# A change to a kernel

A Trainium2 kernel in raw Bass. Each change is traced through the code before it is run; then its result is given, and at the end why.

## The inputs

From the reference program:

~~~python
D_MODEL = 1024
BATCH = 1
SEQ = 256
DEPTH = 2
EPS = 1e-6
GLA_HEADS = 4
GLA_DK = 128
GLA_DV = 256
GLA_GATE_RANK = 16
GLA_GATE_TAU = 16.0
GLA_CHUNK = 64
GLA_PROJ = GLA_HEADS * (2 * GLA_DK + 2 * GLA_DV) + GLA_GATE_RANK
SWA_HEADS = 16
SWA_KV_HEADS = 4
SWA_GROUP = SWA_HEADS // SWA_KV_HEADS
SWA_HEAD_DIM = 64
SWA_WINDOW = 128
SWA_BLOCK = 128
ROT_DIM = SWA_HEAD_DIM // 4
ROPE_THETA = 500000.0
PEER_HEADS = 8
PEER_N_KEYS = 128
PEER_EXPERTS = PEER_N_KEYS * PEER_N_KEYS
PEER_TOPK = 16
PEER_QDIM = 256
PEER_BLOCK = 128
CHUNK = 64
Q_BLOCK = 128
D_FF = 4 * D_MODEL
A_HEADS = 4
A_DQK = 128
A_DV = D_MODEL // A_HEADS
B_HEADS = 8
B_NOPE = 128
B_ROPE = 64
B_VDIM = D_MODEL // B_HEADS
B_QLORA = 384
B_KVLORA = 256
ROPE_THETA_2 = 10000.0
N_A = DEPTH // 2
N_B = DEPTH - N_A
A_PROJ = A_HEADS * (2 * A_DQK + A_DV) + D_MODEL + 2 * A_HEADS
_drawn_inputs = setup_inputs
def setup_inputs(seed=0):
    out = dict(first_inputs(seed))
    for name, value in second_inputs(seed + 1).items():
        if name != "x":
            out[name + "_2"] = value
    return out
def setup_inputs(seed=0):
    import zlib
    import numpy as np
    out = dict(_drawn_inputs(seed))
    spreads = {}
    factors = {'norm_g': 3.314,
     'gla_b_g2': 4.359,
     'gla_norm_g': 7.062,
     'kv_mod_b': 6.407,
     'kv_norm_g': 8.0,
     'swa_sinks': 8.0,
     'mod_b_2': 2.682,
     'norm_g_2': 3.094,
     'a_head_norm_2': 8.0,
     'b_q_norm_2': 8.0,
     'kv_mod_b_2': 8.0,
     'kv_norm_2': 8.0,
     'kv_lora_norm_2': 8.0}
    for name, (base, spread) in spreads.items():
        noise = np.random.default_rng([zlib.crc32(name.encode()), seed]).standard_normal(out[name].shape)
        drawn = base * np.exp(spread * noise) if base else spread * noise
        out[name] = __import__('jax').numpy.asarray(drawn.astype(out[name].dtype))
    for name, factor in factors.items():
        out[name] = (out[name] * factor).astype(out[name].dtype)
    return out
~~~

## The kernel

This version passes the check below. Parts that the changes do not touch are left out, as marked.

~~~python
from contextlib import ExitStack
import numpy as np
import concourse.bass as bass
from concourse import mybir
from concourse.alu_op_type import AluOpType as ALU
ACT = mybir.ActivationFunctionType
AX = mybir.AxisListType.X
F32 = mybir.dt.float32
I32 = mybir.dt.int32
U32 = mybir.dt.uint32
F32R = mybir.dt.float32r
BF16 = mybir.dt.bfloat16
P = 128
D = 1024
DC = D // P
SEQ = 256
# ... lines 17 to 19 left out
RING = 2
# ... lines 21 to 24 left out
CHUNK = 64
SWA_H, SWA_KV, SWA_D = 16, 4, 64
# ... lines 27 to 29 left out
LORA_Q, LORA_KV, NOPE, ROPE, MLA_H = 384, 256, 128, 64, 8
FF = 4096
# ... lines 32 to 39 left out
START = {}
# ... lines 41 to 43 left out
    START[_name] = N_SLABS
# ... lines 45 to 50 left out
TILES = 128
TILE0 = {}
# ... lines 53 to 55 left out
        TILE0[_name] = _at
        _at += 2 * _n
STRIPS = 28
FIRST_STRIPS = 6
LOOP_STRIPS = 6
MOD1 = [0, 6]
# ... lines 62 to 64 left out
SH1, SC1, G1, SH2, SC2, G2 = range(6)
V_STRIPS = [[6, 7, 8, 12, 13, 9], [14, 15, 16, 17, 18, 22]]
SIDE_STRIPS = {"swa": [10, 11], "ml": [19, 20, 21, 26, 27], "mla": [23, 24, 25]}
ORDER = (list(range(FIRST_STRIPS)) + V_STRIPS[0] + SIDE_STRIPS["swa"] + V_STRIPS[1] + SIDE_STRIPS["ml"]
         + SIDE_STRIPS["mla"])
assert sorted(ORDER) == list(range(STRIPS))
PLACE = [ORDER.index(n) for n in range(STRIPS)]
# ... lines 72 to 74 left out
N_COLS = 0
# ... lines 76 to 91 left out
def build(nc, io, marks):
    new_marks = {}
    with ExitStack() as ctx:
        def sb(name, shape, dt=F32):
            return ctx.enter_context(nc.sbuf_tensor(name, shape, dt))
        def sem(name):
# ... lines 98 to 106 stand in the diff
        cols = sb("cols", [P, N_COLS])
        rows = sb("rows", [P, N_ROWS_KEPT])
        subk = sb("subk", [P, 2, 2, KEYS])
        w_gates = sb("w_gates", [P, DC, 8])
        modc = sb("modc", [P, STRIPS, 8])
        c_act = sb("c_act", [P, 16])
        scale_c = sb("scale_c", [P, 8])
# ... lines 114 to 116 left out
        zeros = sb("zeros", [P, P])
        iota = sb("iota", [P, P])
        band = sb("band", [P, 2 * P])
        after = sb("after", [P, 2 * P])
# ... lines 121 to 124 left out
        ps = ctx.enter_context(nc.psum_tensor("ps", [P, 8, BANK], F32))
# ... lines 126 to 128 left out
        split_hi = sb("split_hi", [P, 2, D], F32R)
        split_lo = sb("split_lo", [P, 2, D], F32R)
        with ExitStack() as scope:
# ... lines 132 to 139 stand in the diff
        gate_lo = sb("gate_lo", [P, 2, SEQ], F32R)
# ... lines 141 to 160 left out
        yT = common.take(DC, SEQ)
        LAYER = common.at
        kept = gate[:, LAYER:LAYER + NT * D].rearrange("p (a b) -> p a b", a=NT)
        vector_steps, scalar_steps, tensor_steps, gpsimd_steps = (
# ... lines 165 to 177 stand in the diff
        first_mod_used = sem("first_mod_used")
        mod_landed = [sem("mod_landed0"), sem("mod_landed1")]
        mod_used = sem("mod_used")
        strip_added = sem("strip_added")
        strip_summed = sem("strip_summed")
        strip_stored = sem("strip_stored")
        u_drained, u_copied, u_added = sem("u_drained"), sem("u_copied"), sem("u_added")
        hot_rows, hot_cols = sem("hot_rows"), sem("hot_cols")
        hot_equal = sem("hot_equal")
        mlp_drained, mlp_squared, hid_made = sem("mlp_drained"), sem("mlp_squared"), sem("hid_made")
        hid_hi_made = sem("hid_hi_made")
        routes_full = sem("routes_full")
        out_written = sem("out_written")
# ... lines 191 to 193 left out
            def step(self, mark=None):
                self.n += 1
                if mark:
                    new_marks[mark] = (self.key, self.n)
                return 1
            def wait_ge(self, semaphore, value):
                if self.seen.get(id(semaphore), 0) < value:
                    self.seen[id(semaphore)] = value
                    self.eng.wait_ge(semaphore, value)
        def when(mark):
            key, value = marks.get(mark, ("V", 1))
            return sems[key], value
# ... lines 206 to 217 left out
        ang = G0.take(NT, 40)
# ... lines 219 to 234 stand in the diff
        def first_mod_loads(eng, strips):
            for s in strips:
                for k in range(DC):
                    if s:
                        eng.wait_ge(first_mod_used, (s - 1) * DC + k + 1)
                    eng.dma_start(first_mod[:, k, :], io["mod"][s * DC + k]).then_inc(first_mod_landed[s >= 2][k], 16)
        def first_mod_vector(v, strips):
            v.wait_ge(*when("c_act"))
            for s in strips:
                acc = first_acc[:, s % 2, :]
                if s >= 2:
                    v.wait_ge(*when(f"first_strip{s - 2}.sum"))
                for k in range(DC):
                    v.eng.wait_ge(first_mod_landed[s >= 2][k], 16 * (s + 1 - 2 * (s >= 2)))
                    w = first_mod[:, k, :]
                    if k == 0:
                        ins = nc.vector.tensor_scalar(acc, w, c_act[:, 0:1], None, ALU.mult)
                    else:
                        v.eng.wait_ge(first_mod_used, s * DC + k)
                        ins = nc.vector.scalar_tensor_tensor(out=acc, in0=w, scalar=c_act[:, k:k + 1], in1=acc,
                                                             op0=ALU.mult, op1=ALU.add)
                    ins.then_inc(first_mod_used, 1)
        def first_mod_store(v, strips, bank):
            v.wait_ge(*when(f"first_strip{strips[1]}.sum"))
            for n, s in enumerate(strips):
                nc.vector.tensor_tensor(modc[:, s, :], ps_reg(bank, 8 * n, 8),
                                        cols[:, COLS["mod_b"] + 8 * s:COLS["mod_b"] + 8 * s + 8], ALU.add) \
                    .then_inc(vector_steps, v.step(f"first_strip{s}"))
        def strip_sum_tensor(acc, bank, at=0):
# ... lines 264 to 267 left out
        def first_mod_tensor(t, strips, bank):
            for mark in free[bank]:
                t.wait_ge(*when(mark))
            for n, s in enumerate(strips):
                t.eng.wait_ge(first_mod_used, (s + 1) * DC)
                strip_sum_tensor(first_acc[:, s % 2, :], bank, 8 * n) \
                    .then_inc(tensor_steps, t.step(f"first_strip{s}.sum"))
            free[bank] = [f"first_strip{strips[1]}"]
# ... lines 276 to 374 left out
        def stats_scalar(a, name, after, src=None, n=D, parts=NT):
# ... lines 376 to 390 left out
        def std_scalar(a, name, parts=NT):
            a.wait_ge(*when(f"{name}.var"))
            nc.scalar.activation(stat[:, 32:32 + parts], stat[:, 16:16 + parts], ACT.Sqrt) \
                .then_inc(scalar_steps, a.step(f"{name}.std"))
        def norm_scalar(a, name, after):
            stats_scalar(a, name, after)
            std_scalar(a, name)
# ... lines 398 to 411 stand in the diff
                if c % 2 == 0:
                    for mark in free[b]:
                        t.wait_ge(*when(mark))
                for i in range(NT):
                    for mark in ready(i, c):
# ... lines 417 to 422 left out
        def turned_vector(v, name, dst, mul=None, add=None, bank=0, chunks=DC, out=None):
            for c in range(chunks):
                v.wait_ge(*when(f"{name}.turned{c // 2}"))
                src = ps[:, bank + c // 2, (c % 2) * SEQ:(c % 2 + 1) * SEQ]
                if mul is None:
                    ins = nc.vector.tensor_copy(dst[:, c, :], src)
                elif add is None:
                    ins = nc.vector.tensor_scalar(dst[:, c, :], src, mul(c), None, ALU.mult)
                else:
                    ins = nc.vector.tensor_scalar(dst[:, c, :], src, mul(c), add(c), ALU.mult, ALU.add)
                ins.then_inc(vector_steps, v.step(f"{out or name}.T{c}"))
# ... lines 434 to 439 left out
        def gemm_T(t, name, weights, blocks, chunks, src, ready, bank=0, nbanks=4):
            per = min(blocks, 4 if chunks == 3 else SLAB // (chunks * P))
            for b in range(blocks):
                s = START[weights] + b // per
                w = slab(t, s) if b % per == 0 else ring[:, s % RING, :]
                bk = bank + (b // 2) % nbanks
# ... lines 446 to 460 left out
        def gemm_M(t, name, weights, chunks, per, width, src, ready, bank=0):
# ... lines 462 to 485 left out
        def residual_vector(v, name, ready, bank=0, scale=None, returned=0):
# ... lines 487 to 662 left out
        def gla_scalar(a):
            for g in range(4):
                a.wait_ge(*when(f"gla_qk.full{g}"))
                dst = (q if g < 2 else k)[:, 2 * (g % 2):2 * (g % 2) + 2, :].rearrange("p a b -> p (a b)")
# ... lines 667 to 695 left out
            for i in range(NT):
                for g in range(2):
                    bk = 2 * i + g
# ... lines 699 to 706 left out
        def gla_vector(v):
# ... lines 708 to 760 left out
            for n in range(NCH - 1):
                bk = 4 + 2 * (n % 2)
# ... lines 763 to 824 left out
        assert B.at <= 4224
# ... lines 826 to 839 stand in the diff
            ins.then_inc(lo_free, 1)
        def parts_sum_vector(dst, bank):
            src = ps[:, bank:bank + 2, :].rearrange("p a (q n) -> p a n q", q=2)
            return nc.vector.tensor_reduce(dst.rearrange("p (a n) -> p a n", a=2), src, AX, ALU.add)
        def split_gemm_T(t, name, weights, blocks, parts):
            for b in range(blocks):
                tile = TILE0[weights] + b
                bk = b % 4
# ... lines 848 to 857 stand in the diff
        def peer_score_tensor(t, l):
            split_gemm_T(t, f"pq{l}", f"peer_q{l}", 2 * PEER_H, h_parts)
            for i in range(NT):
                for g in range(2 * PEER_H):
                    bk = 4 + (4 * i + g // 4) % 4
# ... lines 863 to 868 left out
                    if g % 4 == 3:
                        ins.then_inc(tensor_steps, t.step(f"sc{l}.full{i}{g // 4}"))
# ... lines 871 to 875 left out
            def u_slab(i, j):
                t.eng.wait_ge(u_drained, i * 8 + (l * 68 + j + 1))
                for e in range(2):
                    tile = first_tile + 2 * j + e
                    out = ps[:, j % 4, e * SEQ:(e + 1) * SEQ]
                    t.eng.wait_ge(hi_made, i * 16 + (tile + 1))
                    for part in (hT_hi, hT_lo):
# ... lines 883 to 889 stand in the diff
                        if c == 0:
                            ins.then_inc(hi_free, 1)
                    ins.then_inc(lo_free, 1)
            with t.eng.Fori(0, 3) as i:
# ... lines 894 to 900 left out
            def routed(i):
                for j in range(8):
                    routes_group_tensor(t, i * 8 + (2 * l * GROUPS + j - GROUPS), j % 2)
                    t.eng.wait_ge(u_added, i * 8 + (l * 32 + j - 31))
                    if j == 1:
                        t.eng.wait_ge(u_drained, l * 68 + 36)
# ... lines 907 to 913 stand in the diff
            t.seen.clear()
# ... lines 915 to 917 left out
        def split_hi_scalar(a, name, i, j, e, per=4):
            tile = TILE0[name] + 2 * j + e
            s = START[name] + j
            slot = s % RING
            if name in ("v0", "v1"):
                a.eng.wait_ge(lo_free, i * (2 * per) + (tile + 1))
                nc.scalar.activation(gate_hi[:, e, :], at(gate, i, 2 * per * SEQ, (2 * j + e) * SEQ, SEQ), ACT.Copy)
# ... lines 925 to 941 stand in the diff
            v.eng.wait_ge(hi_made, i * 16 + (tile + 1))
            v.eng.wait_ge(lo_free, i * 16 + (tile + 1))
            if name in ("v0", "v1"):
# ... lines 945 to 958 stand in the diff
                    if g < 7:
                        split_hi_scalar(a, f"peer_q{l}", 0, g + 1, e)
            for i in range(NT):
                for g in range(4):
                    a.wait_ge(*when(f"sc{l}.full{i}{g}"))
                    nc.scalar.activation(scores[:, i, 4 * g:4 * g + 4, :].rearrange("p a b -> p (a b)"),
                                         ps[:, 4 + g, :], ACT.Copy).then_inc(scalar_steps, a.step(f"sc{l}.out{i}{g}"))
            for j in range(4):
                nc.scalar.activation(stat[:, 60 + j:61 + j], zeros[:, 0:1], ACT.Copy).then_inc(u_drained, 1)
            def drain(i, j):
                a.eng.wait_ge(lo_free, i * 16 + (TILE0[f"u{l}"] + 2 * j + 4))
# ... lines 970 to 990 left out
            def step(i, first=False):
                for j in range(8):
                    for e in range(2):
                        split_hi_scalar(a, f"u{l}", i, j, e, 8)
                    if j:
                        drain(i, j - 1)
                    elif not first:
                        drain(i - 1, 7)
                    if j == 4 and isinstance(i, int) and i == 3:
                        a.wait_ge(*when(f"chosen{l}"))
                        w = e_sel[:, 2, :, :].rearrange("p a b -> p (a b)")
                        nc.scalar.activation(w, w, ACT.Exp).then_inc(scalar_steps, a.step(f"weights{l}.exp"))
# ... lines 1003 to 1022 left out
            nc.vector.max_index(idx[:, 8:16], vals[:, 8:16], left).then_inc(vector_steps, v.step())
# ... lines 1024 to 1030 stand in the diff
                parts_sum_vector(peer_qT[:, 2 * g:2 * g + 2, :].rearrange("p a b -> p (a b)"), 2 * (g % 2)) \
                    .then_inc(vector_steps, v.step(f"pq{l}.out{g}"))
            for i in range(NT):
                for g in range(4):
                    v.wait_ge(*when(f"sc{l}.out{i}{g}"))
# ... lines 1036 to 1140 left out
        def routes_merge_vector(v, p, i, j):
            v.eng.wait_ge(routes_full, i * 8 + (p * GROUPS + j + 1))
            gv = gate[:, :].rearrange("p (n t) -> p n t", t=SEQ)[:, (p % 2) * HALF:(p % 2 + 1) * HALF, :]
            if isinstance(i, int):
                dst = gv[:, :, 64 * i + 8 * j:64 * i + 8 * j + 8]
            else:
                dst = gv[:, :, bass.ds(i * 64 + 8 * j, 8)]
            nc.vector.tensor_tensor(dst, dst, ps[:, 5 + j % 2, :].rearrange("p (t n) -> p n t", t=8),
                                    ALU.mult).then_inc(banks_free, 1)
        STRIP_CHUNKS = [[0], [1], [2], [3, 4], [5], [6], [7], []]
        def routed_slab_vector(v, name, l, i, j, first, with_strip=False):
            odd = name[0] == "v"
# ... lines 1153 to 1159 stand in the diff
                v.eng.wait_ge(u_drained, (l + 1) * 68 if odd else l * 68 + 4 + 32)
            if not odd and not (first and j == 0):
# ... lines 1162 to 1164 left out
            elif not first:
# ... lines 1166 to 1168 left out
        def u_sum_vector(v, l, i, j):
# ... lines 1170 to 1172 left out
            nc.vector.tensor_tensor(u, u, ps[:, bank:bank + 2, SEQ:2 * SEQ], ALU.add).then_inc(u_added, 1)
# ... lines 1174 to 1204 left out
        def routes_group_tensor(t, n_group, r):
# ... lines 1206 to 1208 left out
            for n in range(8):
                for m in range(W_PARTS):
                    ins = nc.tensor.matmul(ps[:, 5 + r % 2, n * HALF:(n + 1) * HALF], hot_c[r % 2][:, n, :],
# ... lines 1212 to 1228 stand in the diff
                        tile = first_tile + 2 * j + e
                        t.eng.wait_ge(hi_made, i * 16 + (tile + 1))
                        for w, g in ((split_hi, gate_hi), (split_hi, gate_lo), (split_lo, gate_hi)):
# ... lines 1232 to 1238 stand in the diff
                                                           w[:, e, nb * BANK:(nb + 1) * BANK],
                                                           start=False, stop=True, skip_group_check=True)
                                    if n == 0 and nb == 0 and w is split_lo:
                                        ins.then_inc(hi_free, 1)
                        ins.then_inc(lo_free, 1)
# ... lines 1244 to 1290 left out
        def copy_scalar(a, name, dsts, bank, func=ACT.Copy, width=BANK):
# ... lines 1292 to 1318 left out
        def scores_tensor(t, at_, products, ready):
            for mark in ready:
                t.wait_ge(*when(mark))
            for i in range(NT):
                for g in range(at_.groups[i]):
                    bk = at_.bank["s", i, g]
# ... lines 1325 to 1334 left out
        def values_tensor(t, at_, values):
            nm = at_.name
            for i in range(NT):
                for g in range(at_.groups[i]):
                    bk = at_.bank["t", i, g]
# ... lines 1340 to 1349 left out
                for b in range(2):
                    bk = at_.bank["o", i, b]
# ... lines 1352 to 1362 left out
        def softmax_vector(v, at_, dst, scale, mask, sinks=None):
# ... lines 1364 to 1503 left out
        def post_scalar(a, name, bank=0):
# ... lines 1505 to 1511 left out
        def post_vector(v, name, gain, g, row_bank, bank=0):
# ... lines 1513 to 1701 left out
        MLP_STEPS = FF // P // 8
        def mlp_tensor(t, l):
# ... lines 1704 to 1707 left out
            for c in range(DC):
                t.wait_ge(*when(f"m2_{l}.hi{c}"))
                t.wait_ge(*when(f"m2_{l}.lo{c}"))
            with t.eng.Fori(0, MLP_STEPS) as i:
                for j in range(4):
                    t.eng.wait_ge(mlp_drained, i * 4 + (l * 20 + j + 3))
# ... lines 1714 to 1720 stand in the diff
                    t.wait_ge(*when(mark))
# ... lines 1722 to 1724 left out
            def step(i, first):
                for j in range(4):
                    t.eng.wait_ge(hid_made, i * 4 + (l * 16 + j + 1))
                    for e in range(2):
                        tile = TILE0[f"ffn2_{l}"] + 2 * j + e
                        c0 = 2 * j + e
# ... lines 1731 to 1737 stand in the diff
                                    ins = nc.tensor.matmul(ps[:, 4 + 2 * nb + n, :], src,
                                                           w[:, e, nb * BANK:(nb + 1) * BANK],
                                                           start=(first and c0 == 0 and h is hid_hi and w is split_hi),
                                                           stop=True, skip_group_check=True)
                                    if w is split_lo and nb == 0 and n == 0:
                                        ins.then_inc(hi_free, 1)
                        ins.then_inc(lo_free, 1)
# ... lines 1745 to 1749 left out
        def mlp_scalar(a, l, after_):
# ... lines 1751 to 1757 left out
            def hid_hi_scalar(i, j):
                a.eng.wait_ge(mlp_squared, i * 4 + (l * 16 + j + 1))
                hi = hid_hi[:, bass.ds(i * 8 + 2 * j, 2), :].rearrange("p a b -> p (a b)")
                nc.scalar.activation(hi, hid[:, j, :], ACT.Copy).then_inc(hid_hi_made, 1)
            def step(i, first):
                for j in range(4):
                    for e in range(2):
                        split_hi_scalar(a, f"ffn1_{l}", i, j, e)
                    if j:
                        hid_hi_scalar(i, j - 1)
                    elif not first:
                        hid_hi_scalar(i - 1, 3)
            step(0, True)
            with a.eng.Fori(1, MLP_STEPS) as i:
                step(i, False)
            hid_hi_scalar(MLP_STEPS - 1, 3)
            with a.eng.Fori(0, MLP_STEPS) as i:
                for j in range(4):
                    for e in range(2):
# ... lines 1777 to 1782 stand in the diff
            norm_vector(v, f"m2_{l}", col("norm2", 4 * l + 2), MOD2[l] + SC2, MOD2[l] + SH2)
            for c in range(DC):
                v.wait_ge(*when(f"m2_{l}.hi{c}"))
                nc.vector.tensor_tensor(mlp_lo[:, c, :], hT[:, c, :], mlp_hi[:, c, :].bitcast(F32), ALU.subtract) \
                    .then_inc(vector_steps, v.step(f"m2_{l}.lo{c}"))
# ... lines 1788 to 1790 left out
            def square(i, j):
                h = hid[:, j, :]
                v.eng.wait_ge(lo_free, i * 8 + (TILE0[f"ffn1_{l}"] + 2 * j + 4))
                parts_sum_vector(h, 2 * (j % 2)).then_inc(mlp_drained, 1)
                v.eng.wait_ge(mlp_drained, i * 4 + (l * 20 + j + 5))
                nc.vector.scalar_tensor_tensor(out=h, in0=h, scalar=0.0, in1=h, op0=ALU.max, op1=ALU.mult) \
                    .then_inc(mlp_squared, 1)
            def low(i, j):
                hi, lo = (part[:, bass.ds(i * 8 + 2 * j, 2), :].rearrange("p a b -> p (a b)")
# ... lines 1800 to 1817 stand in the diff
        kvT2 = M_.take(DC, SEQ)
# ... lines 1819 to 1833 left out
        def mla_tensor(t):
# ... lines 1835 to 1845 left out
            def products(h, i, kt):
                lo = ROPE * (h // 4)
# ... lines 1848 to 1915 left out
            norm_tensor(t, "n2_1")
# ... lines 1917 to 1923 left out
        def later_scalar(a):
# ... lines 1925 to 1931 left out
            mla_scalar(a)
# ... lines 1933 to 1939 stand in the diff
            last_norm_vector(v)
            mlstm_vector(v)
# ... lines 1942 to 1944 left out
        block = ctx.enter_context(nc.Block())
# ... lines 1946 to 1951 stand in the diff
                if spans and tiles is None and spans[-1][2] is None:
                    spans[-1] = (spans[-1][0], START[name] + n, None)
                else:
                    spans.append((START[name], START[name] + n, tiles))
# ... lines 1956 to 1962 stand in the diff
                    for e in range(2):
                        if k:
                            before, _, tiles_before = spans[k - 1]
                            sp.wait_ge(*used_up(before, tiles_before, s - RING - before, e))
                        sp.dma_start(ring[:, s % RING, halves[e]], io["stream"][s, :, halves[e]]) \
                            .then_inc(slab_landed[s % RING][e], 16)
                with sp.Fori(1, (end - a) // RING) as i:
                    for j in range(RING):
                        for e in range(2):
                            sp.wait_ge(*used_up(a, tiles, i * RING + (j - RING), e))
                            sp.dma_start(ring[:, (a + j) % RING, halves[e]],
                                         io["stream"][bass.ds(i * RING + (a + j), 1), :, halves[e]]
                                         .rearrange("a p n -> (a p) n")).then_inc(slab_landed[(a + j) % RING][e], 16)
                for s in range(a + (end - a) // RING * RING, end):
                    for e in range(2):
                        sp.wait_ge(*used_up(a, tiles, s - RING - a, e))
                        sp.dma_start(ring[:, s % RING, halves[e]], io["stream"][s, :, halves[e]]) \
                            .then_inc(slab_landed[s % RING][e], 16)
            key, n = marks.get("x.final", ("V", 1))
            sp.wait_ge(sems[key], n)
            sp.dma_start(io["out"], x[:, :, :]).then_inc(out_written, 16)
            sp.wait_ge(out_written, 16)
        @block.gpsimd
        def _(pool):
            g = Steps(pool, "G")
            constants_gpsimd(g)
            first_mod_loads(pool, range(2, FIRST_STRIPS))
            for free_at_first in (hi_free, lo_free, banks_free, u_added):
                pool.sem_inc(free_at_first, 2)
            for l in range(2):
# ... lines 1993 to 2000 stand in the diff
                pool.dma_start(kept, io["x_kept"]).then_inc(x_back, 16)
                g.wait_ge(*when(f"peer{l}.full"))
                side_loads_gpsimd(g, ("swa", "ml")[l])
# ... lines 2004 to 2018 stand in the diff
            peer_out_scalar(a, 0)
            later_scalar(a)
        @block.vector
# ... lines 2022 to 2034 stand in the diff
            later_vector(v)
            v.wait_ge(vector_steps, v.n)
            nc.vector.tensor_copy(stat[:, 0:1], stat[:, 0:1]).then_inc(vector_steps, v.step("x.final"))
        @block.tensor
# ... lines 2039 to 2046 stand in the diff
            peer_out_tensor(t, 0)
            later_tensor(t)
    return new_marks
def pack(inputs):
# ... lines 2051 to 2072 left out
    parts = {
# ... lines 2074 to 2120 left out
def kernel(**inputs):
# ... lines 2122 to 2125 left out
    for _ in range(2):
        nc = bacc.Bacc("TRN2", target_bir_lowering=False, num_devices=1)
        io = {name: nc.dram_tensor(f"in_{name}", a.shape, mybir.dt.from_np(a.dtype), kind="ExternalInput").ap()
              for name, a in arrays.items()}
        io["out"] = nc.dram_tensor("out_x", (P, NT, D), F32, kind="ExternalOutput").ap()
        io["x_kept"] = nc.dram_tensor("x_kept", (P, NT, D), F32, kind="Internal").ap()
# ... lines 2132 to 2135 left out
~~~

## The check

Each version is built for the chip and then run in the instruction-level simulator with its race detector on. The run must end, and the outputs must be finite and agree with the reference within bounds. A version can fail by a data race, a semaphore race, a deadlock, NaN or inf, wrong values, a read of memory that it has not written, or a refusal by the build. The simulator fills memory that was never written with NaN and refuses most reads of bytes that still belong to an earlier tile.

## Change 1, to the kernel above

~~~diff
--- before.py
+++ after.py
@@ -98,9 +98,9 @@
             return ctx.enter_context(nc.semaphore(name))
         with ExitStack() as scope:
             scope.enter_context(nc.sbuf_tensor("mlp_room", [P, MLP_ROOM], F32))
-            mlp_parts = scope.enter_context(nc.sbuf_tensor("mlp_parts", [P, 2, DC, SEQ], F32R))
+            mlp_parts = scope.enter_context(nc.sbuf_tensor("mlp_parts", [P, DC, 2, SEQ], F32R))
             hid_hi, hid_lo = (scope.enter_context(nc.sbuf_tensor(n, [P, FF // P, SEQ], F32R)) for n in ("hid_hi", "hid_lo"))
-        mlp_lo, mlp_hi = mlp_parts[:, 0, :, :], mlp_parts[:, 1, :, :]
+        mlp_lo, mlp_hi = mlp_parts[:, :, 0, :], mlp_parts[:, :, 1, :]
         gate = sb("gate", [P, KEYS * SEQ])
         ring = sb("ring", [P, RING, SLAB])
         small = sb("small", [P, 4224])
@@ -132,8 +132,8 @@
             hT = scope.enter_context(nc.sbuf_tensor("hT", [P, DC, SEQ], F32))
             x = scope.enter_context(nc.sbuf_tensor("x", [P, NT, D], F32))
         with ExitStack() as scope:
-            h_parts = scope.enter_context(nc.sbuf_tensor("h_parts", [P, 2, DC, SEQ], F32R))
-        hT_lo, hT_hi = h_parts[:, 0, :, :], h_parts[:, 1, :, :]
+            h_parts = scope.enter_context(nc.sbuf_tensor("h_parts", [P, DC, 2, SEQ], F32R))
+        hT_lo, hT_hi = h_parts[:, :, 0, :], h_parts[:, :, 1, :]
         mod_w = sb("mod_w", [P, 2, D])
         mod_acc = sb("mod_acc", [P, D])[:, :]
         gate_hi = sb("gate_hi", [P, 2, SEQ], F32R)
@@ -165,13 +165,14 @@
             sem("vector_steps"), sem("scalar_steps"), sem("tensor_steps"), sem("gpsimd_steps"))
         slab_landed = [[sem(f"slab_landed{j}_{e}") for e in range(2)] for j in range(RING)]
         slab_used = sem("slab_used")
-        hi_made, lo_made = sem("hi_made"), sem("lo_made")
+        hi_made = sem("hi_made")
+        lo_made = [sem("lo_made_even"), sem("lo_made_odd")]
         gate_lo_made = sem("gate_lo_made")
         hi_free, lo_free = sem("hi_free"), sem("lo_free")
         banks_free = sem("routes_banks_free")
         x_kept, x_back = sem("x_kept"), sem("x_back")
         sems = {"V": vector_steps, "A": scalar_steps, "T": tensor_steps, "G": gpsimd_steps, "S": slab_used, "L": lo_free}
-        inputs_landed = sem("inputs_landed")
+        cols_landed, inputs_landed = sem("cols_landed"), sem("inputs_landed")
         gla_in_landed = sem("gla_inputs_landed")
         head_norm_landed = sem("head_norm_landed")
         first_mod_landed = [[sem(f"first_mod_landed_{q}{k}") for k in range(DC)] for q in ("scalar", "gpsimd")]
@@ -219,16 +220,16 @@
         angq = G0.take(NT, 40)
         GLA_AT = G0.at
         def load_inputs_sync(sp):
-            sp.dma_start(cols[:, :], io["cols"]).then_inc(inputs_landed, 16)
+            sp.dma_start(cols[:, :], io["cols"]).then_inc(cols_landed, 16)
+            sp.dma_start(x[:, :, :], io["x"]).then_inc(inputs_landed, 16)
             sp.dma_start(rows[:, :], io["rows"][0, 0:N_ROWS_KEPT].partition_broadcast(P)).then_inc(inputs_landed, 16)
             sp.dma_start(pos_i[:, :], io["pos"]).then_inc(inputs_landed, 16)
             sp.dma_start(subk[:, :, :, :], io["subk"]).then_inc(inputs_landed, 16)
             sp.dma_start(w_gates[:, :, :], io["w_gates"]).then_inc(inputs_landed, 16)
-            sp.dma_start(x[:, :, :], io["x"]).then_inc(inputs_landed, 16)
             sp.dma_start(gla_wgl, io["w_gl"]).then_inc(inputs_landed, 16)
             sp.dma_start(gla_wg2[0:16], io["w_g2"]).then_inc(inputs_landed, 16)
             sp.dma_start(gla_ng, io["rows"][0, ROWS["gla_norm"]:ROWS["gla_norm"] + DV].partition_broadcast(P)).then_inc(inputs_landed, 16)
-        ALL_INPUTS = 9 * 16
+        ALL_INPUTS = 8 * 16
         def col(name, i=0):
             return cols[:, COLS[name] + 8 * i:COLS[name] + 8 * i + 8]
         mod_slots = [mod_w[:, k, :] for k in range(2)]
@@ -398,14 +399,18 @@
             a.wait_ge(*when(f"{name}.rstd"))
             nc.scalar.activation(xn[:, 1, :], x[:, 1, :], ACT.Copy, scale=stat[:, 49:50]) \
                 .then_inc(scalar_steps, a.step(f"{name}.xn1"))
-        def norm_vector(v, name, gain, sc, sh):
+        def norm_vector(v, name, gain, sc, sh, dst=hT):
+            norm_first_vector(v, name)
+            norm_rest_vector(v, name, gain, sc, sh, dst)
+        def norm_first_vector(v, name):
             rstd_vector(v, name)
             nc.vector.tensor_scalar(xn[:, 0, :], x[:, 0, :], stat[:, 48:49], None, ALU.mult) \
                 .then_inc(vector_steps, v.step(f"{name}.xn0"))
+        def norm_rest_vector(v, name, gain, sc, sh, dst=hT):
             nc.vector.scalar_tensor_tensor(out=scale_c[:, :], in0=modc[:, PLACE[sc], :], scalar=1.0, in1=gain,
                                            op0=ALU.add, op1=ALU.mult).then_inc(vector_steps, v.step())
             v.wait_ge(vector_steps, v.n)
-            turned_vector(v, name, hT, lambda c: scale_c[:, c:c + 1], lambda c: modc[:, PLACE[sh], c:c + 1])
+            turned_vector(v, name, dst, lambda c: scale_c[:, c:c + 1], lambda c: modc[:, PLACE[sh], c:c + 1])
         def turn_tensor(t, name, src, ready, bank=0, chunks=DC):
             for c in range(chunks):
                 b = bank + c // 2
@@ -826,14 +831,19 @@
         def tile_by_parts_tensor(t, bank, e, parts, lo_tiles, ready=None):
             def w(split, c):
                 return split[:, e, c * P:(c + 1) * P]
+            if ready is None:
+                for c in range(DC):
+                    nc.tensor.matmul(ps[:, bank, :], w(split_hi, c), parts[:, c, :, :].rearrange("p a n -> p (a n)"),
+                                     start=(c == 0), stop=False, skip_group_check=True)
+            else:
+                for n in (1, 0):
+                    for c in range(DC):
+                        ready(n, c)
+                        nc.tensor.matmul(ps[:, bank, n * SEQ:(n + 1) * SEQ], w(split_hi, c), parts[:, c, n, :],
+                                         start=(n == 1 and c == 0), stop=False, skip_group_check=True)
+            t.eng.wait_ge(lo_made[e], lo_tiles)
             for c in range(DC):
-                if ready is not None:
-                    ready(c)
-                nc.tensor.matmul(ps[:, bank, :].rearrange("p (a n) -> p a n", a=2), w(split_hi, c), parts[:, :, c, :],
-                                 start=(c == 0), stop=False, skip_group_check=True)
-            t.eng.wait_ge(lo_made, lo_tiles)
-            for c in range(DC):
-                ins = nc.tensor.matmul(ps[:, bank, SEQ:2 * SEQ], w(split_lo, c), parts[:, 1, c, :],
+                ins = nc.tensor.matmul(ps[:, bank, SEQ:2 * SEQ], w(split_lo, c), parts[:, c, 1, :],
                                        start=False, stop=(c == DC - 1), skip_group_check=True)
                 if c == 0:
                     ins.then_inc(hi_free, 1)
@@ -848,10 +858,9 @@
                 for mark in free[bk]:
                     t.wait_ge(*when(mark))
                 t.eng.wait_ge(hi_made, tile + 1)
-                def ready(c):
-                    t.wait_ge(*when(f"{name}.hi{c}"))
-                    t.wait_ge(*when(f"{name}.lo{c}"))
-                tile_by_parts_tensor(t, bk, b % 2, parts, tile + 1, ready)
+                def ready(n, c):
+                    t.wait_ge(*when(f"{name}.{('lo', 'hi')[n]}{c}"))
+                tile_by_parts_tensor(t, bk, b % 2, parts, tile // 2 + 1, None if b else ready)
                 free[bk] = [f"{name}.out{b // 2}"]
                 if b % 2:
                     new_marks[f"{name}.full{b // 2}"] = ("L", 2 + tile + 1)
@@ -883,7 +892,7 @@
                         for c in range(DC):
                             nc.tensor.matmul(out, split_hi[:, e, c * P:(c + 1) * P], part[:, c, :],
                                              start=(part is hT_hi and c == 0), stop=False)
-                    t.eng.wait_ge(lo_made, i * 16 + (tile + 1))
+                    t.eng.wait_ge(lo_made[e], i * 8 + (tile // 2 + 1))
                     for c in range(DC):
                         ins = nc.tensor.matmul(out, split_lo[:, e, c * P:(c + 1) * P], hT_hi[:, c, :],
                                                start=False, stop=(c == DC - 1))
@@ -907,7 +916,7 @@
                     for e in range(2):
                         tile = first_tile + 2 * j + e
                         t.eng.wait_ge(hi_made, i * 16 + (tile + 1))
-                        tile_by_parts_tensor(t, (2 * j + e) % 4, e, h_parts, i * 16 + (tile + 1))
+                        tile_by_parts_tensor(t, (2 * j + e) % 4, e, h_parts, i * 8 + (tile // 2 + 1))
             t.eng.wait_ge(u_drained, l * 68 + 34)
             with t.eng.Fori(4, 8) as i:
                 routed(i)
@@ -925,17 +934,19 @@
             a.eng.wait_ge(slab_landed[slot][e], i * (8 * per) + 16 * (s // RING + 1))
             a.eng.wait_ge(hi_free, i * (2 * per) + (tile + 1))
             nc.scalar.activation(split_hi[:, e, :], ring[:, slot, e * D:(e + 1) * D], ACT.Copy).then_inc(hi_made, 1)
-        def split_lo_gpsimd(g, name, i0, i1):
-            g.eng.wait_ge(lo_made, i0 * 8 + TILE0[name])
-            with g.eng.Fori(i0, i1) as i:
+        def split_lo_gpsimd(g, name, steps):
+            for e in range(2):
+                if TILE0[name]:
+                    g.eng.wait_ge(lo_made[e], TILE0[name] // 2)
+            with g.eng.Fori(0, steps) as i:
                 for j in range(4):
                     slot = (START[name] + j) % RING
-                    for e in range(2):
+                    for e in range(1 if name[0] == "f" else 2):
                         tile = TILE0[name] + 2 * j + e
                         g.eng.wait_ge(hi_made, i * 8 + (tile + 1))
                         g.eng.wait_ge(lo_free, i * 8 + (tile + 1))
                         nc.gpsimd.tensor_tensor(split_lo[:, e, :], ring[:, slot, e * D:(e + 1) * D],
-                                                split_hi[:, e, :].bitcast(F32), ALU.subtract).then_inc(lo_made, 1)
+                                                split_hi[:, e, :].bitcast(F32), ALU.subtract).then_inc(lo_made[e], 1)
             g.seen.clear()
         def split_lo_vector(v, name, i, j, e):
             tile = TILE0[name] + 2 * j + e
@@ -945,14 +956,14 @@
                 nc.vector.tensor_tensor(gate_lo[:, e, :], at(gate, i, 16 * SEQ, (2 * j + e) * SEQ, SEQ),
                                         gate_hi[:, e, :].bitcast(F32), ALU.subtract).then_inc(gate_lo_made, 1)
             nc.vector.tensor_tensor(split_lo[:, e, :], ring[:, (START[name] + j) % RING, e * D:(e + 1) * D],
-                                    split_hi[:, e, :].bitcast(F32), ALU.subtract).then_inc(lo_made, 1)
+                                    split_hi[:, e, :].bitcast(F32), ALU.subtract).then_inc(lo_made[e], 1)
         def peer_score_scalar(a, l):
             for e in range(2):
                 split_hi_scalar(a, f"peer_q{l}", 0, 0, e)
             a.wait_ge(x_kept, 16 * (l + 1))
             for c in range(DC):
                 a.wait_ge(*when(f"n2_{l}.T{c}"))
-                nc.scalar.activation(hT_hi[:, c, :], hT[:, c, :], ACT.Copy) \
+                nc.scalar.activation(hT_hi[:, c, :], yT[:, c, :], ACT.Copy) \
                     .then_inc(scalar_steps, a.step(f"pq{l}.hi{c}"))
             for g in range(8):
                 for e in range(2):
@@ -1024,7 +1035,7 @@
         def peer_choose_vector(v, l):
             for c in range(DC):
                 v.wait_ge(*when(f"pq{l}.hi{c}"))
-                nc.vector.tensor_tensor(hT_lo[:, c, :], hT[:, c, :], hT_hi[:, c, :].bitcast(F32), ALU.subtract) \
+                nc.vector.tensor_tensor(hT_lo[:, c, :], yT[:, c, :], hT_hi[:, c, :].bitcast(F32), ALU.subtract) \
                     .then_inc(vector_steps, v.step(f"pq{l}.lo{c}"))
             for g in range(8):
                 v.wait_ge(*when(f"pq{l}.full{g}"))
@@ -1153,7 +1164,8 @@
             p = 2 * l + odd
             routes_group_vector(v, p, i, j, first)
             if first and j == 0 and not odd:
-                v.eng.wait_ge(lo_made, TILE0[name] + TILES // 2)
+                for e in range(2):
+                    v.eng.wait_ge(lo_made[e], (TILE0[name] + TILES // 2) // 2)
             for e in range(2):
                 split_lo_vector(v, name, i, j + (0 if odd else 32), e)
             if first and j == 1:
@@ -1212,17 +1224,18 @@
                                            hot_r[r % 2][m][:, n, :], start=(m == 0), stop=(m == W_PARTS - 1))
             ins.then_inc(routes_full, 1)
         def peer_out_tensor(t, l):
-            t.eng.wait_ge(u_added, (l + 1) * 32 + 2)
-            for b in range(4):
-                for n in range(4):
-                    nc.tensor.matmul(ps[:, b, n * P:(n + 1) * P], zeros[:, :], zeros[:, :], start=(n == 0), stop=True,
-                                     skip_group_check=True)
             first_tile = TILE0[f"v{l}"]
             before = LOOP_STRIPS * DC * l
             def body(i, routes, strip):
                 for j in range(8):
                     if routes:
                         routes_group_tensor(t, i * 8 + ((2 * l + 1) * GROUPS + j), j % 2)
+                    if isinstance(i, int) and i == j == 0:
+                        t.eng.wait_ge(u_added, (l + 1) * 32 + 2)
+                        for b in range(4):
+                            for n in range(4):
+                                nc.tensor.matmul(ps[:, b, n * P:(n + 1) * P], zeros[:, :], zeros[:, :], start=(n == 0),
+                                                 stop=True, skip_group_check=True)
                     if j == 7 and strip:
                         strip_sum(t, i * DC + (before - DC))
                     for e in range(2):
@@ -1232,7 +1245,7 @@
                             if g is gate_lo:
                                 t.eng.wait_ge(gate_lo_made, i * 16 + (TILES * l + 2 * j + e + 1))
                             if w is split_lo:
-                                t.eng.wait_ge(lo_made, i * 16 + (tile + 1))
+                                t.eng.wait_ge(lo_made[e], i * 8 + (tile // 2 + 1))
                             for n in range(NT):
                                 for nb in range(2):
                                     ins = nc.tensor.matmul(ps[:, 2 * nb + n, :], g[:, e, n * P:(n + 1) * P],
@@ -1714,7 +1727,7 @@
                     for e in range(2):
                         tile = TILE0[f"ffn1_{l}"] + 2 * j + e
                         t.eng.wait_ge(hi_made, i * 8 + (tile + 1))
-                        tile_by_parts_tensor(t, (2 * j + e) % 4, e, mlp_parts, i * 8 + (tile + 1))
+                        tile_by_parts_tensor(t, (2 * j + e) % 4, e, mlp_parts, i * 4 + (tile // 2 + 1))
             t.seen.clear()
             for b in range(4, 8):
                 for mark in free[b]:
@@ -1731,7 +1744,7 @@
                         t.eng.wait_ge(hi_made, i * 8 + (tile + 1))
                         for w, h in ((split_hi, hid_hi), (split_hi, hid_lo), (split_lo, hid_hi)):
                             if w is split_lo:
-                                t.eng.wait_ge(lo_made, i * 8 + (tile + 1))
+                                t.eng.wait_ge(lo_made[e], i * 4 + (tile // 2 + 1))
                             for nb in range(2):
                                 for n in range(NT):
                                     src = h[:, 8 * i + c0, n * P:(n + 1) * P]
@@ -1777,6 +1790,12 @@
                         split_hi_scalar(a, f"ffn2_{l}", i, j, e)
             a.seen.clear()
             post_scalar(a, f"f2_{l}", 4)
+        def ffn_lo_vector(v, name, i, j):
+            tile = TILE0[name] + 2 * j + 1
+            v.eng.wait_ge(hi_made, i * 8 + (tile + 1))
+            v.eng.wait_ge(lo_free, i * 8 + (tile + 1))
+            nc.vector.tensor_tensor(split_lo[:, 1, :], ring[:, (START[name] + j) % RING, D:2 * D],
+                                    split_hi[:, 1, :].bitcast(F32), ALU.subtract).then_inc(lo_made[1], 1)
         def mlp_vector(v, l):
             if l == 1:
                 side_stores_vector(v, "mla", 7)
@@ -1800,18 +1819,23 @@
                           for part in (hid_hi, hid_lo))
                 v.eng.wait_ge(hid_hi_made, i * 4 + (l * 16 + j + 1))
                 nc.vector.tensor_tensor(lo, hid[:, j, :], hi.bitcast(F32), ALU.subtract).then_inc(hid_made, 1)
+            def hidden(i, j, first=False):
+                ffn_lo_vector(v, f"ffn1_{l}", i, j)
+                if j or not first:
+                    square(i if j else i - 1, (j - 1) % 4)
+                if j >= 2 or not first:
+                    low(i if j >= 2 else i - 1, (j - 2) % 4)
             for j in range(4):
-                square(0, j)
-                if j:
-                    low(0, j - 1)
+                hidden(0, j, True)
             with v.eng.Fori(1, MLP_STEPS) as i:
                 for j in range(4):
-                    square(i, j)
-                    if j:
-                        low(i, j - 1)
-                    else:
-                        low(i - 1, 3)
-            low(MLP_STEPS - 1, 3)
+                    hidden(i, j)
+            square(MLP_STEPS - 1, 3)
+            for j in (2, 3):
+                low(MLP_STEPS - 1, j)
+            with v.eng.Fori(0, MLP_STEPS) as i:
+                for j in range(4):
+                    ffn_lo_vector(v, f"ffn2_{l}", i, j)
             v.seen.clear()
             post_rest_vector(v, f"f2_{l}", 0, bank=4)
         M_ = Area(gate, LAYER)
@@ -1933,7 +1957,7 @@
             mlp_scalar(a, 1, "mla_out.x")
         def later_vector(v):
             swa_vector(v)
-            norm_vector(v, "n2_1", col("norm1", 3), MOD1[1] + SC2, MOD1[1] + SH2)
+            norm_vector(v, "n2_1", col("norm1", 3), MOD1[1] + SC2, MOD1[1] + SH2, yT)
             peer_choose_vector(v, 1)
             peer_routes_vector(v, 1)
             peer_out_vector(v, 1)
@@ -1946,6 +1970,7 @@
         @block.sync
         def _(sp):
             load_inputs_sync(sp)
+            first_mod_loads(sp, (1,))
             spans = []
             for name, n in PLAN:
                 tiles = TILE0.get(name)
@@ -1956,7 +1981,7 @@
             def used_up(a, tiles, n, e):
                 if tiles is None:
                     return slab_used, n + (PLAIN[a])
-                return lo_made, n * 2 + (tiles + e + 1)
+                return lo_made[e], n + (tiles // 2 + 1)
             halves = [slice(e * D, (e + 1) * D) for e in range(2)]
             for k, (a, end, tiles) in enumerate(spans):
                 for s in (a, a + 1):
@@ -1993,8 +2018,8 @@
                 for i in range(NT):
                     g.wait_ge(*when(f"n2_{l}.xn{i}"))
                 pool.dma_start(io["x_kept"], x[:, :, :]).then_inc(x_kept, 16)
-                split_lo_gpsimd(g, f"peer_q{l}", 0, 2)
-                split_lo_gpsimd(g, f"u{l}", 0, 8)
+                split_lo_gpsimd(g, f"peer_q{l}", 2)
+                split_lo_gpsimd(g, f"u{l}", 8)
                 strip_loads_gpsimd(pool, l)
                 pool.wait_ge(lo_free, TILE0[f"v{l}"] + 2 + (LAYER + NT * D) // SEQ)
                 pool.wait_ge(x_kept, 16 * (l + 1))
@@ -2004,15 +2029,16 @@
             for name in ("ffn1_0", "ffn2_0", "ffn1_1", "ffn2_1"):
                 if name == "ffn1_1":
                     side_loads_gpsimd(g, "mla")
-                split_lo_gpsimd(g, name, 0, 4)
+                split_lo_gpsimd(g, name, 4)
         @block.scalar
         def _(act):
             a = Steps(act, "A")
+            first_mod_loads(act, (0,))
+            act.wait_ge(cols_landed, 16)
+            nc.scalar.activation(c_act[:, :], cols[:, 0:16], ACT.Silu).then_inc(scalar_steps, a.step("c_act"))
             act.wait_ge(inputs_landed, ALL_INPUTS)
-            nc.scalar.activation(c_act[:, :], cols[:, 0:16], ACT.Silu).then_inc(scalar_steps, a.step("c_act"))
-            first_mod_loads(act, (0, 1))
+            norm_scalar(a, "n1", [])
             trig_scalar(a)
-            norm_scalar(a, "n1", [])
             gla_scalar(a)
             norm_scalar(a, "n2_0", ["gla_out.x"])
             peer_score_scalar(a, 0)
@@ -2022,13 +2048,16 @@
         def _(dve):
             v = Steps(dve, "V")
             v.wait_ge(*when("constants"))
+            first_mod_vector(v, (0,))
+            norm_first_vector(v, "n1")
+            first_mod_vector(v, (1,))
+            first_mod_store(v, (0, 1), 4)
+            v.wait_ge(vector_steps, v.n)
+            norm_rest_vector(v, "n1", col("norm1", 0), MOD1[0] + SC1, MOD1[0] + SH1)
             trig_vector(v)
-            first_mod_vector(v, (0, 1))
-            first_mod_store(v, (0, 1), 0)
-            norm_vector(v, "n1", col("norm1", 0), MOD1[0] + SC1, MOD1[0] + SH1)
             first_mod_vector(v, (2, 3))
             gla_vector(v)
-            norm_vector(v, "n2_0", col("norm1", 1), MOD1[0] + SC2, MOD1[0] + SH2)
+            norm_vector(v, "n2_0", col("norm1", 1), MOD1[0] + SC2, MOD1[0] + SH2, yT)
             peer_choose_vector(v, 0)
             peer_routes_vector(v, 0)
             peer_out_vector(v, 0)
@@ -2039,8 +2068,8 @@
         def _(pe):
             t = Steps(pe, "T")
             t.wait_ge(*when("constants"))
-            first_mod_tensor(t, (0, 1), 0)
             norm_tensor(t, "n1")
+            first_mod_tensor(t, (0, 1), 4)
             gla_tensor(t)
             norm_tensor(t, "n2_0")
             peer_score_tensor(t, 0)
~~~

### Trace

1. The hunks, in order.
   - `mlp_parts` and `h_parts` go from `[P, 2, DC, SEQ]` to `[P, DC, 2, SEQ]`, with the hi and lo views recut.
   - `lo_made` becomes two semaphores. `cols_landed` is new, the x load moves up, and `ALL_INPUTS` is 8*16.
   - `norm_vector` is split in two and takes `dst`.
   - `tile_by_parts_tensor` has a new operand shape and order, and `ready(n, c)` is passed only for b = 0.
   - `split_lo_gpsimd` takes only e = 0 for the ffn names. `ffn_lo_vector` takes e = 1, and the mlp vector pipeline is rescheduled.
   - The peer phase reads `yT` in place of `hT`.
   - The zero matmuls of `peer_out_tensor` move behind the first routes group.
   - `used_up` is recounted.
   - Startup order changes on SP, ACT, Vector and Tensor. The first strips use bank 4.

2. Input counts. The DMAs on `inputs_landed` are x, rows, pos, subk, w_gates, w_gl, w_g2 and gla_ng, which is 8 and gives 128. `cols` has its own semaphore with one DMA, waited at 16. Vector reads `cols` in `first_mod_store` after `v.wait_ge(*when("c_act"))`, and ACT made c_act after `cols_landed`. That covers the moved read.

3. Two queues now increment `first_mod_landed[0][k]`: ACT for s = 0, SP for s = 1. Can the second increment fill the first wait? SP waits `first_mod_used >= 0*8+k+1`. Vector produces that only after its own wait of 16 on the same semaphore. The second DMA is therefore issued after the first landed in full. The Trainium skill's DMA page warns of two in-flight DMAs sharing a semaphore; these two are never in flight together. The same wait orders the overwrite of `first_mod[:, k, :]`.

4. Startup cycle?
   - ACT: loads s = 0, c_act, n1 stats, then waits n1.rstd.
   - Vector: strip 0, then rstd and xn0, strip 1, then waits first_strip1.sum.
   - SP: input loads first, then strip 1, released by strip 0's uses.
   - Tensor: n1 turns into banks 0..3 need xn0 and xn1, both available before Vector's store. Then come the strip sums at 8 and 16 uses.
   Vector stores from bank 4, then drains the turns, then runs trig, while ACT enters trig after xn1. The chain goes forward only.

5. Is modc visible to `norm_rest_vector`? The former rstd step between them is gone, but `v.wait_ge(vector_steps, v.n)` stands between the store and the scale computation. scale_c is then waited for again. The Vector page says program order does not protect such a read, and both waits are there.

6. Aliasing of h_parts. hT is 8 KiB and x 8 KiB in the scope, and h_parts is 16 KiB over both. With the new interleave, hi[0] lies at 1..2 KiB, inside hT, so a source in hT would be destroyed. All three users changed: both n2 norms write `yT`, and the scalar hi and vector lo lines read `yT`. hi[4..7] and lo[4..7] lie on x. ACT waits `x_kept` at 16*(l+1) first, and lo waits for hi. The x_kept DMA follows both xn marks.

7. Is yT free, and does it live long enough? It lies in gate. The n2_0 stats wait gla_out.x, after the output product that presumably consumes yT. Gate is rewritten by drains, which wait `lo_free` of u tiles. Tensor reached those after the b = 0 waits on every pq.lo{c}. The last yT read is thus ordered before that write. Gate's other writers are partly left out.

8. mod_w, mod_acc, gate_hi and gate_lo follow at the h_parts address. gate_hi is written at the first v tile. `lo_free >= tile+1` alone would leave the last u tile reading. ACT's own last drain waits `TILE0 + 2*j + 4`, both tiles of the slab, if that drain precedes v. Each part is still read through the last u tile. The guards of the strip loads are left out.

9. Products. `parts[:, c, :, :]` flattened is 512 contiguous fp32, one bank, with lo in columns 0..255 and hi in 256..511. The low pass adds split_lo·hi at 256..511, and the sum takes both halves. For b = 0, n = 1 goes first with start at c = 0. By the PSUM page that clears the bits of the whole bank, so n = 0, c = 0 overwrites and later ones add. Marks: n = 1 gives "hi", n = 0 gives "lo". For b > 0 no mark is needed, since b = 0 on the same queue has waited for all sixteen.

10. lo_made counts. TILE0 is even, so tile t increments `lo_made[t%2]` as number t//2+1. u0 with TILE0 = 16, i = 2, j = 3, e = 1 is tile 55: the wait is 2*8 + (23//2+1) = 28 and 55//2+1 = 28. For ffn, 8 tiles a trip give i*4. `used_up` for slab n gives n + tiles//2 + 1, matching tile tiles+2n+e.

11. Are increments from two engines ordered? Gpsimd makes peer_q and half of u. Vector waits both semaphores at (TILE0+64)//2 before its first u tile, and v is Vector's. peer_q1 makes gpsimd wait both at TILE0//2. In ffn the even one is gpsimd's after that wait. The odd one stays with Vector, whose v1 tiles came before. No wait is met by rival increments.

12. MLP pipeline, first trips.
   - hidden(0,0): odd lo of slab 0.
   - hidden(0,1): lo of slab 1 needs slab 0 done (lo_free), then square(0).
   - hidden(0,2): lo of slab 2 needs slab 1, square(1), low(0).
   Could slab 2 on Tensor block it? Its threshold j+3 = 5 seems too high from zero drains. The per-layer stride is 20 for 16 drains and square's own wait is j+5, so four are pre-given. One drain suffices, and that is square(0) in hidden(0,1).
   low(0) needs ACT's hid_hi(0), which comes after the slab 1 splits and square(0), both earlier. No cycle.

13. Middle and last trips. At i = 1, j = 0 come square(0,3) and low(0,2). At j = 1 come square(1,0) and low(0,3). At the end, square(3,3), low(3,2) and low(3,3) follow, and ACT's trailing hid_hi(3,3) feeds the last. That makes 16 squares and 16 lows. hid[:, 0] is rewritten by square(1,0) in hidden(1,1), after low(0,0) in hidden(0,2), which had waited for hid_hi. Then the ffn2 odd tiles run. Tensor needs hid_made, already issued, so nothing circles.

14. Zeroing banks 0..3. The block now runs at `isinstance(i, int) and i == j == 0`, before that slab's matmuls and after the u_added wait. The routes group ahead of it uses bank 5. Does body get called with a plain 0? The call lines are left out. The strip index `i * DC + (before - DC)` fits trip 0 being peeled. Without that call the accumulation would start on stale sums.

15. New operands. `ffn_lo_vector` is an SBUF subtract over all partitions, starting in one quadrant. It writes split_lo[:, 1] after lo_free tile+1, which means tile-2 is consumed. Gpsimd writes the other half. SP reloads the odd ring half only on lo_made[1].

16. No printed line yields a fault. The riskiest new access is the write of hT_hi across the old hT bytes, closed by the move of the source to `yT` and by `x_kept`. Left over are the unseen body(0) call, the scratch of trig and stats, and the strip-load guards. The forecast is that the version runs to the end with right values.

Verdict before the run: it passes the check (chance of passing: 80 in 100).

### Result

The version passed the check. It also gave the right result on a Trainium2 chip.

## Why change 1 passed

A near version failed with a data race:

~~~text
RaceCondition: Single-core race (core 0)
WRITE(h_parts) without proper synchronization with prior op WRITE(hT) which is DVE instruction #158, but this WRITE is only synchronized with DVE instructions through #157.
Prior Instruction I-4981 : DVE TensorScalarPtr out=[dt.float32@hT_set+256:[[2048, 128], [1, 256]]] in=[dt.float32@ps_set+256:[[4096, 128], [1, 256]], dt.float32@scale_c_set+1:[[8, 128], [1, 1]], dt.float32@modc_set+25:[[224, 128], [1, 1]]] op0=AluOpType.mult reverse0=False op1=AluOpType.add reverse1=False apply_transpose=False is_tensor_scalar_addr=False is_scalar_tensor_tensor=False is_tensor_tensor_scan=False negate_second_output=False  update:S[vector_steps]++1
[cut]
~~~

From that version to this one:

~~~diff
--- before.py
+++ after.py
@@ -400,16 +400,16 @@
             nc.scalar.activation(xn[:, 1, :], x[:, 1, :], ACT.Copy, scale=stat[:, 49:50]) \
                 .then_inc(scalar_steps, a.step(f"{name}.xn1"))
-        def norm_vector(v, name, gain, sc, sh):
+        def norm_vector(v, name, gain, sc, sh, dst=hT):
             norm_first_vector(v, name)
-            norm_rest_vector(v, name, gain, sc, sh)
+            norm_rest_vector(v, name, gain, sc, sh, dst)
         def norm_first_vector(v, name):
             rstd_vector(v, name)
             nc.vector.tensor_scalar(xn[:, 0, :], x[:, 0, :], stat[:, 48:49], None, ALU.mult) \
                 .then_inc(vector_steps, v.step(f"{name}.xn0"))
-        def norm_rest_vector(v, name, gain, sc, sh):
+        def norm_rest_vector(v, name, gain, sc, sh, dst=hT):
             nc.vector.scalar_tensor_tensor(out=scale_c[:, :], in0=modc[:, PLACE[sc], :], scalar=1.0, in1=gain,
                                            op0=ALU.add, op1=ALU.mult).then_inc(vector_steps, v.step())
             v.wait_ge(vector_steps, v.n)
-            turned_vector(v, name, hT, lambda c: scale_c[:, c:c + 1], lambda c: modc[:, PLACE[sh], c:c + 1])
+            turned_vector(v, name, dst, lambda c: scale_c[:, c:c + 1], lambda c: modc[:, PLACE[sh], c:c + 1])
         def turn_tensor(t, name, src, ready, bank=0, chunks=DC):
             for c in range(chunks):
@@ -964,5 +964,5 @@
             for c in range(DC):
                 a.wait_ge(*when(f"n2_{l}.T{c}"))
-                nc.scalar.activation(hT_hi[:, c, :], hT[:, c, :], ACT.Copy) \
+                nc.scalar.activation(hT_hi[:, c, :], yT[:, c, :], ACT.Copy) \
                     .then_inc(scalar_steps, a.step(f"pq{l}.hi{c}"))
             for g in range(8):
@@ -1036,5 +1036,5 @@
             for c in range(DC):
                 v.wait_ge(*when(f"pq{l}.hi{c}"))
-                nc.vector.tensor_tensor(hT_lo[:, c, :], hT[:, c, :], hT_hi[:, c, :].bitcast(F32), ALU.subtract) \
+                nc.vector.tensor_tensor(hT_lo[:, c, :], yT[:, c, :], hT_hi[:, c, :].bitcast(F32), ALU.subtract) \
                     .then_inc(vector_steps, v.step(f"pq{l}.lo{c}"))
             for g in range(8):
@@ -1958,5 +1958,5 @@
         def later_vector(v):
             swa_vector(v)
-            norm_vector(v, "n2_1", col("norm1", 3), MOD1[1] + SC2, MOD1[1] + SH2)
+            norm_vector(v, "n2_1", col("norm1", 3), MOD1[1] + SC2, MOD1[1] + SH2, yT)
             peer_choose_vector(v, 1)
             peer_routes_vector(v, 1)
@@ -2058,5 +2058,5 @@
             first_mod_vector(v, (2, 3))
             gla_vector(v)
-            norm_vector(v, "n2_0", col("norm1", 1), MOD1[0] + SC2, MOD1[0] + SH2)
+            norm_vector(v, "n2_0", col("norm1", 1), MOD1[0] + SC2, MOD1[0] + SH2, yT)
             peer_choose_vector(v, 0)
             peer_routes_vector(v, 0)
~~~

The weak place is the new interleave of `h_parts`, which shares bytes with `hT` and `x`. In the `[P, 2, DC, SEQ]` layout the lo half covered `hT` chunk for chunk and the hi half lay on `x`. Splitting in place was safe there: lo[c] replaced only `hT[c]`, the chunk it had just read.

With `[P, DC, 2, SEQ]`, hi[c] starts at float 512c + 256. So hi[0] covers floats 256 to 511, which are `hT` chunk 1.

The near version's message names exactly that. The prior op is the `TensorScalarPtr` writing `hT_set+256` with scalars `scale_c_set+1` and `modc_set+25`. That is chunk c = 1 of `turned_vector`, and 25 = 8·3 + 1 is place 3, the n2_0 shift. ACT has waited only for `n2_{l}.T0`, hence "only synchronized with DVE instructions through #157", while #158 writes chunk 1. The later writer is cut from the message; it is likely the `hT_hi[:, 0, :]` copy.

More waits alone, with the chunks still split in ascending order, would still have lost data, since hi[0] replaces chunk 1 before chunk 1 is split.

This version writes both n2 norms to `yT`, and the hi and lo lines read `yT`, so nothing live stays in the `hT` bytes. `a.wait_ge(x_kept, 16 * (l + 1))` protects the `x` bytes. The rule comes from the code's overlay and the message. The near version on a chip: not run.

The trace in hindsight. The forecast was right. Step 6 decided it: it placed hi[0] at 1..2 KiB inside `hT` and closed the overlap with the move to `yT`. It spoke of destroyed source data; the checker reported the same overlap as two unordered writes.



Step 7 rested on a guess, "presumably consumes yT", and on gate writers left out. Step 8 was conditional on the place of the last drain and left the strip-load guards open. Step 14 left the `body(0)` call open. The passing run shows no race or wrong value from these in the simulator, and the chip's right result agrees; neither shows which left-out line does the guarding. The recounts in steps 10, 12 and 13 hold: 28, 5, and 16 squares with 16 lows.

To carry over. When the layout of a buffer that overlays its own source is changed, recompute for each chunk which source chunk its bytes now cover. Then check that the covered chunk has been written and read already, or that the source has moved elsewhere in every writer and reader.
